# A change to a kernel

A Trainium2 kernel in raw Bass. Each change is traced through the code before it is run; then its result is given, and at the end why.

## The inputs

From the reference program:

~~~python
D_MODEL = 1024
BATCH = 1
SEQ = 512
DEPTH = 2
GRID_W = 64
N_MIXERS = 2
NA_HEADS = 16
NA_HEAD_DIM = D_MODEL // NA_HEADS
NA_KH = 8
NA_KW = 16
DA_HEADS = 8
DA_HEAD_DIM = D_MODEL // (2 * DA_HEADS)
Q_BLOCK = 128
T5_BUCKETS = 32
T5_MAX_DIST = 128
D_FF = 2816
CONV_WIDTH = 3
PLE_DIM = 256
N_NORMS = 5
N_A_LAYERS = (DEPTH + 1) // 2
N_B_LAYERS = DEPTH // 2
EPS = 1e-6
DEPTH_2 = 1
CHUNK = 64
HEAD_DIM = 64
N_MIX_HEADS = D_MODEL // HEAD_DIM
MLA_HEADS = N_MIX_HEADS // 4
RWKV_HEADS = (N_MIX_HEADS - MLA_HEADS) // 2
GDN_HEADS = N_MIX_HEADS - MLA_HEADS - RWKV_HEADS
RWKV_WIDTH = RWKV_HEADS * HEAD_DIM
MLA_WIDTH = MLA_HEADS * HEAD_DIM
GDN_WIDTH = GDN_HEADS * HEAD_DIM
MIX_WIDTH = RWKV_WIDTH + MLA_WIDTH + GDN_WIDTH
RWKV_DECAY_LORA = 64
RWKV_ICLR_LORA = 64
RWKV_GATE_LORA = 128
RWKV_GN_EPS = 64e-5
MLA_NOPE_DIM = 64
MLA_ROPE_DIM = 32
MLA_QK_DIM = MLA_NOPE_DIM + MLA_ROPE_DIM
MLA_V_DIM = HEAD_DIM
MLA_Q_LORA = 256
MLA_KV_LORA = 128
ROPE_BASE = 10000.0
def setup_inputs(seed=0):
    out = dict(first_inputs(seed))
    for name, value in second_inputs(seed + 1).items():
        if name != "x":
            out[name + "_2"] = value
    return out
def setup_inputs(seed=0):
    import zlib
    import numpy as np
    out = dict(_drawn_inputs(seed))
    spreads = {}
    factors = {'t5_table': 3.665,
     'ffn_conv_b': 3.503,
     'rwkv_w2_2': 8.0,
     'rwkv_a0_2': 8.0,
     'rwkv_k_k_2': 2.976,
     'rwkv_k_a_2': 2.774,
     'rwkv_gn_g_2': 8.0,
     'rwkv_gn_b_2': 53.357,
     'mla_q_norm_g_2': 8.0,
     'mla_w_uq_2': 2.777,
     'mla_kv_norm_g_2': 8.0,
     'mla_q_qk_g_2': 8.0,
     'mla_k_qk_g_2': 8.0,
     'gdn_o_norm_g_2': 7.171,
     'ln_ffn_g_2': 4.636,
     'rwkv_r_k_2': 2.807}
    for name, (base, spread) in spreads.items():
        noise = np.random.default_rng([zlib.crc32(name.encode()), seed]).standard_normal(out[name].shape)
        drawn = base * np.exp(spread * noise) if base else spread * noise
        out[name] = jnp.asarray(drawn.astype(out[name].dtype))
    for name, factor in factors.items():
        out[name] = (out[name] * factor).astype(out[name].dtype)
    return out
~~~

## The kernel

This version passes the check below. Parts that the changes do not touch are left out, as marked.

~~~python
import math
from collections import namedtuple
from contextlib import ExitStack
import numpy as np
import concourse.bass as bass
from concourse import mybir
F32 = mybir.dt.float32
F32R = mybir.dt.float32r
I32 = mybir.dt.int32
ALU = mybir.AluOpType
ACT = mybir.ActivationFunctionType
AX = mybir.AxisListType
LN_EXP = "natural_log_exp_and_others"
P = 128
S = 512
TT = S // P
D = 1024
# ... lines 18 to 22 left out
KC = 32
KEY_BASE = [min(max(QC * b - NA_KW // 2, 0), GRID_W - KC) for b in range(NB)]
# ... lines 25 to 33 left out
CHUNK = 64
NCH = S // CHUNK
MIX_T = 3
MLA_HEADS, MLA_QK, MLA_NOPE, MLA_ROPE = 4, 96, 64, 32
# ... lines 38 to 104 left out
MLA_CONSTS = {n: (P * j, P if n != "freq" else 1) for j, n in enumerate(
    ("rope_of0", "rope_of1", "nope_of0", "nope_of1", "same32", "rot4", "rep", "rot_rep", "freq"))}
N_MLA_CONSTS = 8 * P + 1
def mla_constants():
# ... lines 109 to 118 left out
    half = MLA_ROPE // 2
    rot = np.zeros((MLA_ROPE, MLA_ROPE), np.float32)
    for r in range(half):
        rot[half + r, r] = -1.0
        rot[r, half + r] = 1.0
# ... lines 124 to 126 left out
    f = np.float32(10000.0) ** (-np.arange(0, 32, 2, dtype=np.float32) / np.float32(32))
    put("freq", np.tile(f, P // half)[:, None])
    return c
class Program:
# ... lines 131 to 136 stand in the diff
        self.ring = self.sb("ring", [P, RING, BLK * P])
        self.par = self.sb("par", [P, N_PARAMS])
        self.const = self.sb("const", [P, N_CONSTS])
        self.ring_full = [ctx.enter_context(nc.semaphore(f"ring_full{i}")) for i in range(RING)]
        self.chunk_split = ctx.enter_context(nc.semaphore("chunk_split"))
        self.const_loaded = ctx.enter_context(nc.semaphore("const_loaded"))
        self.par_loaded = ctx.enter_context(nc.semaphore("par_loaded"))
        self.x_loaded = [ctx.enter_context(nc.semaphore(f"x_loaded{j}")) for j in range(DT)]
        self.chunk_done = ctx.enter_context(nc.semaphore("chunk_done"))
        self.g = 0
    def c(self, name, rows=slice(0, P)):
        at, n = CONSTS[name]
        return self.const[rows, at:at + n]
    def p(self, name, j=0, rows=slice(0, P)):
        return self.par[rows, PARAMS[name] + j:PARAMS[name] + j + 1]
    def refill(self, sp, n, after=0):
        w = self.dram["weights"]
# ... lines 154 to 165 left out
class Stage:
    def __init__(self, prog, name):
        self.k, self.name, self.sems = prog, name, {}
    def __enter__(self):
        self.ctx = ExitStack()
# ... lines 171 to 179 left out
    def sem(self, name):
        self.sems[name] = self.k.nc.alloc_semaphore(f"{self.name}_{name}")
        return self.sems[name]
    def sb(self, name, shape, dt=F32):
        return self.ctx.enter_context(self.k.nc.sbuf_tensor(f"{self.name}_{name}", shape, dt))
    def ps(self, name, shape):
        return self.ctx.enter_context(self.k.nc.psum_tensor(f"{self.name}_{name}", shape, F32))
class Splitter:
    def __init__(self, k, st, rhs_tiles, rhs_slots=None, slots=SLOTS):
# ... lines 189 to 194 left out
        self.w_rounded, self.rhs_rounded, self.rhs_split = (
            st.sem(n) for n in ("w_rounded", "rhs_rounded", "rhs_split"))
# ... lines 197 to 200 left out
    def round_chunk(self, act, turn, c):
# ... lines 202 to 205 left out
        act.activation(self.w_hi[:, c % self.slots, :], k.ring[:, g % RING, :], ACT.Copy).then_inc(self.w_rounded, 1)
    def split_chunk(self, dve, turn, c):
        k, g = self.k, self.g0 + c
        dve.wait_ge(self.w_rounded, turn * RING + (c + 1))
        dve.tensor_tensor(self.w_lo[:, c % self.slots, :], k.ring[:, g % RING, :], self.w_hi[:, c % self.slots, :].bitcast(F32),
                          ALU.subtract).then_inc(k.chunk_split, 1)
    def round_rhs(self, act, src, slot):
        act.activation(self.hi(slot), src, ACT.Copy).then_inc(self.rhs_rounded, 1)
    def split_rhs(self, dve, src, slot, ready):
        dve.wait_ge(self.rhs_rounded, ready)
        dve.tensor_tensor(self.lo(slot), src, self.hi(slot).bitcast(F32),
                          ALU.subtract).then_inc(self.rhs_split, 1)
    def multiply(self, pe, psum, c, block, rhs_slot, start, stop):
        cols = slice(block * P, block * P + P)
# ... lines 220 to 223 left out
def linker(eng, sem):
    count = [0]
    def link(ins):
        ins.then_inc(sem, 1)
        count[0] += 1
        eng.wait_ge(sem, count[0])
    return link
def load_weights(k, sp, g):
    sp.dma_start(k.ring[:, g, :], k.dram["weights"][g, :, :]).then_inc(k.ring_full[g], 16)
def load_start(k, sp):
    load_weights(k, sp, 0)
    for j in range(DT):
        sp.dma_start(k.X[:, j, :], k.dram["xT"][j * P:j * P + P, :]).then_inc(k.x_loaded[j], 16)
# ... lines 237 to 241 left out
class Front:
    def __init__(self, k, st, splitter, rhs=None, pre=None, ms=None):
        self.k, self.s, self.rhs, self.pre = k, splitter, rhs, pre
        if pre:
            self.ms = ms if ms is not None else st.ps("ms", [P, 2, S])
            self.squared, self.gathered, self.summed, self.lned, self.rstd_done = (
                st.sem(n) for n in ("squared", "gathered", "summed", "lned", "rstd_done"))
    def scalar(self, act):
        k, s = self.k, self.s
        s.round_chunk(act, 0, 0)
        for j in range(DT):
            if self.pre:
                act.activation(s.r_hi[:, j, :], k.X[:, j, :], ACT.Copy, scale=k.p(self.pre, j)).then_inc(s.rhs_rounded, 1)
# ... lines 255 to 258 left out
        if self.pre:
            for j in range(DT):
                act.activation(k.H[:, j, :], k.X[:, j, :], ACT.Square).then_inc(self.squared, 1)
# ... lines 262 to 269 left out
    def vector(self, dve):
        k, s = self.k, self.s
        s.split_chunk(dve, 0, 0)
        for j in range(DT):
            if self.pre:
                dve.wait_ge(s.rhs_rounded, j + 1)
                dve.scalar_tensor_tensor(out=s.r_lo[:, j, :], in0=k.X[:, j, :], scalar=k.p(self.pre, j),
                                         in1=s.r_hi[:, j, :].bitcast(F32), op0=ALU.mult,
                                         op1=ALU.subtract).then_inc(s.rhs_split, 1)
# ... lines 279 to 357 left out
def project(k, name, n_tiles, rhs, evacuation, pre=None):
    with Stage(k, name) as st:
# ... lines 360 to 362 left out
        bank_free = st.sem("bank_free")
# ... lines 364 to 414 left out
def up_down(k, name, n_up, n_down, evacuation, mid, pre):
    with Stage(k, name) as st:
# ... lines 417 to 419 left out
        bank_free, tile_done, added, stored = (st.sem(n) for n in ("bank_free", "tile_done", "added", "stored"))
# ... lines 421 to 434 left out
        with k.nc.Block() as block:
            @block.sync
            def _(sp):
                k.refill(sp, n_up + n_down)
                for o in range(DT):
                    sp.wait_ge(added, o + 1)
                    sp.dma_start(k.dram["outT"][o * P:o * P + P, :], k.X[:, o, :]).then_inc(stored, 16)
# ... lines 442 to 479 left out
            def _(dve):
# ... lines 481 to 490 left out
                for o in range(DT):
                    out_done(dve, o)
                    dve.tensor_tensor(k.X[:, o, :], k.X[:, o, :], out(o), ALU.add).then_inc(added, 1)
# ... lines 494 to 515 left out
def added_out(k):
    def evacuation(st, bank, tile_done, bank_free):
        def vector(dve, turn, j):
            tile_done(dve, turn, j)
            dve.tensor_tensor(k.X[:, turn * 4 + j, :], k.X[:, turn * 4 + j, :], bank(j),
# ... lines 521 to 523 left out
def ffn_in_out(k, layer, mid):
    cw = [PARAMS[f"cw{layer}{j}"] for j in range(3)]
    cb = PARAMS[f"cb{layer}"]
    def evacuation(st, bank, tile_done, bank_free):
        gate, conv, gelu, value = (k.H[:, 2 * n:2 * n + 2, :] for n in range(4))
        step, gelu_done, mid_done = (st.sem(f"ffn{layer}_{n}") for n in ("step", "gelu_done", "mid_done"))
# ... lines 530 to 532 left out
        def vector(dve, turn, j):
# ... lines 534 to 545 left out
            for side, (tap, dst, src) in enumerate(((0, slice(1, S), slice(0, S - 1)), (2, slice(0, S - 1), slice(1, S)))):
# ... lines 547 to 568 left out
        order += [(0, t), (1, t)] + ([(2, t - 1)] if t else [])
    return order + [(2, DT - 1)]
Attention = namedtuple("Attention", "sync tensor vector scalar round_x square_x lo_x gather_x", defaults=(None,) * 4)
def neighborhood(k, st, sp_, banks, sb, rhs, out):
    KEYS = GRID_H * KC
# ... lines 574 to 579 stand in the diff
    e = k.H[:, :, :].rearrange("p (n b) (h j) -> p n (b h) j", n=4, j=KEYS)
    et = sb("et", [P, 2, 2 * NB, P])
    vt = sb("vt", [P, 2 * NB, P])
    nmax, tot, inv = (sb(n, [P, 4, NB]) for n in ("nmax", "tot", "inv"))
    acc = banks[:, 0:3, :]
    s_ps = banks[:, 3:5, :].rearrange("p h (b j) -> p h b j", j=KEYS)
# ... lines 586 to 594 stand in the diff
    def slot(t, h):
        return 2 * (t % 2) + h
    def half(h):
        return slice(64 * h, 64 * h + 64)
    def by_block(x):
        return x.rearrange("p (r b c) -> p b r c", b=NB, c=QC)
    def window(x, b):
        return x.rearrange("p (r c) -> p r c", c=GRID_W)[:, :, KEY_BASE[b]:KEY_BASE[b] + KC]
    def turn_of(t, kind):
        return 3 * t + kind
    def sync(sp):
        def load_bias(t):
            if t >= 2:
                sp.wait_ge(added, 4 * (t - 1))
            for h in range(2):
                sp.dma_start(bias[:, slot(t, h), :, :],
                             k.dram["window_bias"][2 * t + h].rearrange("p (b j) -> p b j", b=NB)).then_inc(bias_loaded[slot(t, h)], 16)
        load_start(k, sp)
        sp.dma_start(k.const[:, :], k.dram["consts"]).then_inc(k.const_loaded, 16)
        load_bias(0)
        load_bias(1)
        for c in range(N):
            sp.wait_ge(k.chunk_split, g0 + c + 1)
            sp.dma_start(k.ring[:, (g0 + c) % RING, :], k.dram["weights"][g0 + c + RING, :, :]).then_inc(
# ... lines 619 to 624 stand in the diff
            if c >= 3:
                pe.wait_ge(evacuated, c - 2)
            pe.wait_ge(k.chunk_split, g0 + c + 1)
            for b in range(DT):
# ... lines 629 to 634 left out
        def mean_square():
            pe.wait_ge(k.const_loaded, 16)
            for j in range(4):
                pe.wait_ge(gathered, j + 1)
                mm = pe.matmul(banks[:, 7, :], k.c("ones"), k.H[:, 2 * j, :], start=j == 0, stop=j == 3)
# ... lines 640 to 652 stand in the diff
            if turn_of(t, h):
                pe.wait_ge(t_free, turn_of(t, h))
            for n in range(2 * NB):
                mm = pe.transpose(t_ps[:, n, :], e[:, slot(t, h), n // 2, (n % 2) * P:(n % 2) * P + P], k.c("ident"))
            mm.then_inc(turned, 1)
        def turn_values(t):
            pe.wait_ge(evacuated, AT[2, t] + 1)
            pe.wait_ge(t_free, turn_of(t, 2))
            for n in range(2 * NB):
                mm = pe.transpose(t_ps[:, n, :], vb[:, t % 2, n // 2, (n % 2) * P:(n % 2) * P + P], k.c("ident"))
            mm.then_inc(turned, 1)
        def weigh(t):
            pe.wait_ge(t_free, turn_of(t, 3))
            pe.wait_ge(out_split, t) if t else pe.wait_ge(rstd_done, 1)
            for b in range(NB):
                for part in range(2):
                    for h in range(2):
                        mm = pe.matmul(o_ps[half(h), b, :], vt[:, 2 * b + part, half(h)], et[:, h, 2 * b + part, :],
                                       start=part == 0, stop=part == 1)
            mm.then_inc(weighed, 1)
# ... lines 673 to 676 left out
        for t in range(PAIRS):
# ... lines 678 to 701 left out
        last = PAIRS - 1
        def wo_part(tile, first, end):
            if first == 0:
                pe.wait_ge(evacuated, N - 2 + tile)
            if tile == 0:
                pe.wait_ge(out_split, end)
# ... lines 708 to 726 left out
    def vector(dve):
        def split(c):
            sp_.split_chunk(dve, 0, c)
        def evacuate(tile):
            kind, t = tile
            c = AT[tile]
            dve.wait_ge(k.chunk_done, g0 + c + 1)
            if t >= 2:
                if kind < 2:
                    dve.wait_ge(scored, 2 * (t - 1))
                else:
                    dve.wait_ge(turned, turn_of(t - 2, 2) + 1)
            if kind == 0:
                dve.tensor_tensor(qb[:, t % 2, :].rearrange("p (b r c) -> p r b c", b=NB, c=QC),
                                  acc[:, c % 3, :].rearrange("p (r b c) -> p r b c", b=NB, c=QC),
                                  k.rstd[:, :].rearrange("p (r b c) -> p r b c", b=NB, c=QC), ALU.mult).then_inc(evacuated, 1)
            elif kind == 1:
                dve.scalar_tensor_tensor(out=kb[:, t % 2, :], in0=acc[:, c % 3, :], scalar=NA_SCALE, in1=k.rstd[:, :],
                                         op0=ALU.mult, op1=ALU.mult).then_inc(evacuated, 1)
            else:
                for b in range(NB):
                    ins = dve.tensor_tensor(vb[:, t % 2, b, :].rearrange("p (r c) -> p r c", c=KC), window(acc[:, c % 3, :], b),
                                            window(k.rstd[:, :], b), ALU.mult)
                ins.then_inc(evacuated, 1)
            split(c + SLOTS)
        def add_bias(t, part):
            for h in range(2):
                dve.wait_ge(scored, 2 * t + part + 1)
                if part == 0:
                    dve.wait_ge(bias_loaded[slot(t, h)], 16 * (t // 2 + 1))
                    if t >= 2:
                        dve.wait_ge(turned, turn_of(t - 2, h) + 1)
                dve.tensor_tensor(e[:, slot(t, h), 2 * part:2 * part + 2, :], s_ps[:, h, :, :],
                                  bias[:, slot(t, h), 2 * part:2 * part + 2, :], ALU.add).then_inc(added, 1)
        def maxima(t):
            for h in range(2):
                dve.wait_ge(added, 4 * t + 3 + h)
                dve.tensor_reduce(nmax[:, slot(t, h), :], e[:, slot(t, h), :, :], AX.X, ALU.max, negate=True).then_inc(maxed, 1)
        def normalise(t):
            for h in range(2):
                dve.wait_ge(exped, NB * (2 * t + h + 1))
                dve.reciprocal(inv[:, slot(t, h), :], tot[:, slot(t, h), :]).then_inc(inverted, 1)
                dve.wait_ge(inverted, 2 * t + h + 1)
                dve.tensor_tensor(e[:, slot(t, h), :, :], e[:, slot(t, h), :, :],
                                  inv[:, slot(t, h), :].unsqueeze(2).broadcast_to([P, NB, KEYS]), ALU.mult).then_inc(normed, 1)
        dve.memset(vt[:, 0:TT, :], 1.0).then_inc(warm_set, 1)
        def heads_lo(t):
# ... lines 774 to 779 stand in the diff
            dve.scalar_tensor_tensor(out=sp_.lo(rhs[j]), in0=k.X[:, j, :], scalar=k.p("g00", j), in1=sp_.hi(rhs[j]).bitcast(F32),
                                     op0=ALU.mult, op1=ALU.subtract).then_inc(sp_.rhs_split, 1)
        split(1)
        split(2)
        for j in range(4):
# ... lines 785 to 788 left out
        for t in range(PAIRS):
            evacuate((0, t))
            if t >= 3:
                heads_lo(t - 3)
            if t == 1:
                add_bias(0, 0)
# ... lines 795 to 806 stand in the diff
            if t == 1:
                normalise(0)
            add_bias(t, 0)
        last = PAIRS - 1
        add_bias(last, 1)
        maxima(last)
        heads_lo(last - 2)
        evacuate((2, last))
        normalise(last)
        heads_lo(last - 1)
        heads_lo(last)
# ... lines 818 to 823 stand in the diff
                for b in range(NB):
                    act.activation(e[:, slot(t, h), b, :], e[:, slot(t, h), b, :], ACT.Exp, bias=nmax[:, slot(t, h), b:b + 1],
                                   accum_out=tot[:, slot(t, h), b:b + 1]).then_inc(exped, 1)
        def weights_out(t, h):
            act.wait_ge(turned, turn_of(t, h) + 1)
            if t:
                act.wait_ge(weighed, t)
            act.activation(et[:, h, :, :], t_ps[:, :, :], ACT.Copy).then_inc(t_free, 1)
        def values_out(t):
            act.wait_ge(turned, turn_of(t, 2) + 1)
            if t:
                act.wait_ge(weighed, t)
            act.activation(vt[:, :, :], t_ps[:, :, :], ACT.Copy).then_inc(t_free, 1)
        def heads_out(t):
            act.wait_ge(weighed, t + 1)
            act.activation(by_block(sp_.hi(out[t])), o_ps.rearrange("p b (r c) -> p b r c", c=QC), ACT.Copy).then_inc(o_out, 1)
        act.dma_start(k.par[:, :], k.dram["params"]).then_inc(k.par_loaded, 16)
        sp_.round_chunk(act, 0, 0)
        act.wait_ge(k.par_loaded, 16)
        for j in range(DT):
            act.wait_ge(k.x_loaded[j], 16)
            act.activation(sp_.hi(rhs[j]), k.X[:, j, :], ACT.Copy, scale=k.p("g00", j)).then_inc(sp_.rhs_rounded, 1)
        sp_.round_chunk(act, 0, 1)
        sp_.round_chunk(act, 0, 2)
        for j in range(DT):
            act.activation(k.H[:, j, :], k.X[:, j, :], ACT.Square).then_inc(squared, 1)
        sp_.round_chunk(act, 0, 3)
        act.preload_act_table_set(LN_EXP)
        act.wait_ge(summed, 1)
        act.activation(k.rstd[:, :], banks[:, 7, :], ACT.Ln, scale=1.0 / D, bias=k.eps[:, 0:1]).then_inc(lned, 1)
        act.wait_ge(lned, 1)
# ... lines 855 to 860 stand in the diff
                weights_out(t - 2, 1)
# ... lines 862 to 867 stand in the diff
                weights_out(0, 1)
            if t >= 2:
                values_out(t - 2)
            if t == 0:
# ... lines 872 to 876 left out
        last = PAIRS - 1
# ... lines 878 to 887 left out
def differential(k, st, sp_, banks, sb, rhs, out, at, rhs_at):
# ... lines 889 to 891 left out
    ORDER = qkv_order()
    AT = {tile: n for n, tile in enumerate(ORDER)}
    LAG_T, LAG_O = 2, 6
    qb, kb, vb = (sb(n, [P, 2, S]) for n in ("qb", "kb", "vb"))
# ... lines 896 to 908 left out
    s_ps = banks[:, 3:5, :]
    t_ps = banks[:, 5, :].rearrange("p (t s) -> p t s", s=P)
    o_ps, m_ps = banks[:, 6, :], banks[:, 7, :]
    (x_squared, gathered, x_summed, lned, rstd_done, evacuated, lam_loaded, prep, lam_exped, scored, added, maxed, exped, inverted,
     halved, mixed, turned, t_free, weighed, o_out, squared, summed, ms_out, rs_done, normed, out_rounded, out_split) = (st.sem(f"da_{n}") for n in (
         "x_squared", "gathered", "x_summed", "lned", "rstd_done", "evacuated", "lam_loaded", "prep", "lam_exped", "scored", "added",
         "maxed", "exped", "inverted", "halved", "mixed", "turned", "t_free", "weighed", "o_out", "squared", "summed", "ms_out",
         "rs_done", "normed", "out_rounded", "out_split"))
    rel_loaded = [st.sem(f"da_rel_loaded{n}") for n in range(2)]
# ... lines 918 to 930 left out
    def half(m):
        return slice(64 * m, 64 * m + 64)
    def sync(sp, buffers_free):
        def load_rel(h):
            if h >= 2:
                sp.wait_ge(added, TT * (h - 1))
            sp.dma_start(rel[:, h % 2, :], k.dram["t5_rel"][h, :, :]).then_inc(rel_loaded[h % 2], 16)
        for c in range(N):
            if c == FIRST:
                buffers_free(sp)
                sp.dma_start(lam[:, :, :], bass.AP(k.dram["da_lambda"].tensor, 0, [[0, P], [1, 256]])).then_inc(lam_loaded, 16)
# ... lines 942 to 944 left out
            sp.dma_start(k.ring[:, (g0 + c) % RING, :], k.dram["weights"][g0 + c + RING, :, :]).then_inc(
# ... lines 946 to 948 left out
    def tensor(pe, wo):
# ... lines 950 to 957 left out
        def blocks(first, last):
            for n in range(first, last):
                c, b = divmod(n, DT)
                if b == 0:
                    if c > FIRST:
                        pe.wait_ge(evacuated, c - 2)
# ... lines 964 to 972 left out
        def score(n):
            h, i = divmod(n, TT)
            if i == 0:
                pe.wait_ge(evacuated, AT[1, h] + 1)
            if n:
                pe.wait_ge(added, n)
            for m in range(2):
                mm = pe.matmul(s_ps[:, m, :], qb[half(m), h % 2, i * P:i * P + P], kb[half(m), h % 2, :], start=True, stop=True)
            mm.then_inc(scored, 1)
        def turn_weights(n):
            pe.wait_ge(mixed, n + 1)
            if n:
                pe.wait_ge(t_free, turn_w(n))
            for t in range(TT):
                mm = pe.transpose(t_ps[:, t, :], w[:, n % 2, t * P:t * P + P], k.c("ident"))
            mm.then_inc(turned, 1)
        def turn_values(h):
            pe.wait_ge(evacuated, AT[2, h] + 1)
            pe.wait_ge(t_free, turn_v(h))
            for t in range(TT):
                mm = pe.transpose(t_ps[:, t, :], vb[:, h % 2, t * P:t * P + P], k.c("ident"))
            mm.then_inc(turned, 1)
        def weigh(n):
            h, i = divmod(n, TT)
            pe.wait_ge(t_free, max(turn_w(n), turn_v(h)) + 1)
            if i == 0 and h:
                pe.wait_ge(o_out, h)
            for t in range(TT):
                mm = pe.matmul(o_ps[:, i * P:i * P + P], vt[:, t, :], wt[:, n % LAG_O, t, :], start=t == 0, stop=t == TT - 1)
            mm.then_inc(weighed, 1)
# ... lines 1003 to 1006 left out
        def wo_part(tile, first, end):
            if first == 0:
                pe.wait_ge(evacuated, N - 2 + tile)
            if tile == 0:
                pe.wait_ge(out_split, end)
# ... lines 1012 to 1045 left out
    def vector(dve):
# ... lines 1047 to 1049 left out
        def evacuate(c):
            kind, h = ORDER[c]
            dve.wait_ge(k.chunk_done, g0 + c + 1)
            if h >= 2:
                if kind < 2:
                    dve.wait_ge(scored, TT * (h - 1))
                else:
                    dve.wait_ge(turned, turn_v(h - 2) + 1)
            dst = (qb, kb, vb)[kind][:, h % 2, :]
            dve.scalar_tensor_tensor(out=dst, in0=bank(c), scalar=1.0 if kind else 64 ** -0.5, in1=k.rstd[:, :],
                                     op0=ALU.mult, op1=ALU.mult).then_inc(evacuated, 1)
            split(c + SLOTS)
        def add_bias(n):
            h, i = divmod(n, TT)
            dve.wait_ge(scored, n + 1)
# ... lines 1065 to 1068 left out
            dve.tensor_tensor(e[:, n % 2, :, :], s_ps, rel[:, h % 2, at:at + S].unsqueeze(1).broadcast_to([P, 2, S]),
                              ALU.add).then_inc(added, 1)
            dve.wait_ge(added, n + 1)
            dve.tensor_reduce(nmax[:, n % 2, :], e[:, n % 2, :, :], AX.X, ALU.max, negate=True).then_inc(maxed, 1)
# ... lines 1073 to 1077 left out
        def mix(n):
            dve.wait_ge(inverted, 2 * n + 2)
            dve.wait_ge(halved, n + 1)
            if n >= 2:
                dve.wait_ge(turned, turn_w(n - 2) + 1)
            dve.scalar_tensor_tensor(out=w[:, n % 2, :], in0=e[:, n % 2, 1, :], scalar=inv[:, n % 2, 1:2],
                                     in1=e[:, n % 2, 0, :], op0=ALU.mult, op1=ALU.add).then_inc(mixed, 1)
        def norm(h):
            dve.wait_ge(rs_done, h + 1)
            dve.scalar_tensor_tensor(out=heads[:, h % 2, :], in0=heads[:, h % 2, :], scalar=subg[:, 0:1], in1=ms[:, h % 2, :],
                                     op0=ALU.mult, op1=ALU.mult).then_inc(normed, 1)
        def heads_lo(h):
            dve.wait_ge(out_rounded, h + 1)
            dve.tensor_tensor(sp_.lo(out[h]), heads[:, h % 2, :], sp_.hi(out[h]).bitcast(F32), ALU.subtract).then_inc(out_split, 1)
        dve.wait_ge(lam_loaded, 16)
        link(dve.tensor_tensor(lprod[:, :, :], lam[:, 0:4:2, :], lam[:, 1:4:2, :], ALU.mult))
        link(dve.tensor_reduce(lsum[:, :], lprod[:, :, :], AX.X, ALU.add))
        dve.wait_ge(rstd_done, 1)
        for n in range(NBLK + 1):
            if n == 0:
# ... lines 1098 to 1100 left out
                link(dve.tensor_tensor(nlam[:, 1:2], lexp[:, 1:2], lexp[:, 0:1], ALU.subtract))
# ... lines 1102 to 1111 left out
            if n >= 13 and n % TT == 1:
                norm((n - 13) // TT)
            if n >= 15 and n % TT == 3:
                heads_lo((n - 15) // TT)
        for h in range((NBLK - 13) // TT + 1, DA_HEADS):
            norm(h)
            heads_lo(h)
    def scalar(act):
        def round_ahead(c):
            sp_.round_chunk(act, 0, at + c + SLOTS)
        def weights_out(n):
            act.wait_ge(turned, turn_w(n) + 1)
            if n >= LAG_O:
                act.wait_ge(weighed, n - LAG_O + 1)
            act.activation(wt[:, n % LAG_O, :, :], t_ps, ACT.Copy).then_inc(t_free, 1)
        def values_out(h):
            act.wait_ge(turned, turn_v(h) + 1)
            if h:
                act.wait_ge(weighed, TT * h)
            act.activation(vt[:, :, :], t_ps, ACT.Copy).then_inc(t_free, 1)
        def scale_half(n):
            act.wait_ge(inverted, 2 * n + 1)
            act.activation(e[:, n % 2, 0, :], e[:, n % 2, 0, :], ACT.Copy, scale=inv[:, n % 2, 0:1]).then_inc(halved, 1)
# ... lines 1135 to 1139 left out
        def head_out(h):
            act.wait_ge(weighed, TT * (h + 1))
            if h >= 2:
                act.wait_ge(summed, h - 1)
                act.wait_ge(out_split, h - 1)
            act.activation(heads[:, h % 2, :], o_ps, ACT.Copy).then_inc(o_out, 1)
            act.wait_ge(o_out, h + 1)
            act.activation(sq[:, h % 2, :], heads[:, h % 2, :], ACT.Square).then_inc(squared, 1)
        def round_head(h):
            act.wait_ge(normed, h + 1)
            act.activation(sp_.hi(out[h]), heads[:, h % 2, :], ACT.Copy).then_inc(out_rounded, 1)
        def rsqrt(h):
            act.wait_ge(summed, h + 1)
            if h >= 2:
                act.wait_ge(normed, h - 1)
# ... lines 1155 to 1185 left out
    def round_x(act, j):
        act.activation(sp_.hi(rhs[j]), k.X[:, j, :], ACT.Copy, scale=k.p("g10", j)).then_inc(sp_.rhs_rounded, 1)
    def square_x(act, j):
        act.activation(k.H[:, j, :], k.X[:, j, :], ACT.Square).then_inc(x_squared, 1)
    def lo_x(dve, j):
        dve.wait_ge(sp_.rhs_rounded, rhs_at + j + 1)
        dve.scalar_tensor_tensor(out=sp_.lo(rhs[j]), in0=k.X[:, j, :], scalar=k.p("g10", j), in1=sp_.hi(rhs[j]).bitcast(F32),
                                 op0=ALU.mult, op1=ALU.subtract).then_inc(sp_.rhs_split, 1)
# ... lines 1194 to 1199 left out
def layer_tail(k, st, sp_, banks, pt, sb, layer, wo_slot, one, two, att, nxt):
    QKV = LAYER_CHUNKS * layer
    WO, PA, UP, DOWN, PB, GATE = (QKV + n for n in (24, 32, 33, 33 + 2 * FT, 33 + 3 * FT, 34 + 3 * FT))
    RHS = LAYER_RHS * layer
# ... lines 1204 to 1211 left out
             "m_low", "m_high", "pb_done", "pb_out", "pre_done", "gated", "prod_done", "gate_added")
    s = {n: st.sem(f"tail{layer}_{n}") for n in names}
    g0 = k.g
    down_bank = [4, 5, 6, 7, 0, 1, 2, 3]
# ... lines 1216 to 1221 stand in the diff
    def out(o):
        return banks[:, down_bank[o], :]
    def chunk_done(eng, c):
        eng.wait_ge(k.chunk_done, g0 + c + 1)
# ... lines 1226 to 1237 left out
    def slot(norm, j):
        return (up_slot, gate_slot)[norm][j]
    ev = ffn_in_out(k, layer, mid)(st, up_bank, up_done, s["bank_free"])
    def sync(sp, pt_free=None, buffers_free=None):
        if pt_free:
            pt_free(sp)
        sp.dma_start(pt[:, :, :], k.dram["pT"][layer].rearrange("(t p) s -> p t s", p=P)).then_inc(s["pt_loaded"], 16)
        att.sync(sp, buffers_free) if buffers_free else att.sync(sp)
        k.refill(sp, GATE + DT - WO, WO)
    def tensor(pe):
# ... lines 1248 to 1266 left out
        def first_tiles(at, norm, bank):
            for b in range(DT):
                pe.wait_ge(sp_.rhs_split, RHS + (DT if norm == 0 else 2 * DT + FT) + b + 1)
                for j in range(FIRST):
                    if b == 0:
                        weights(at + j)
                    mm = sp_.multiply(pe, bank(j), at + j, b, slot(norm, b), b == 0, b == DT - 1)
# ... lines 1274 to 1298 left out
        wo(pe, FIRST, 3 if layer else 0, DT)
# ... lines 1300 to 1363 left out
    def scalar(act):
        def round_embedding(at):
            for b in range(PLE_T):
                act.activation(sp_.hi(at[b]), pt[:, b, :], ACT.Copy).then_inc(s["pt_rounded"], 1)
# ... lines 1368 to 1372 left out
        def embedding_out(f):
            proj_done(act, f)
            if f < 4:
                act.activation(proj_a[:, f, :], banks[:, pa_bank[f], :], ACT.Copy).then_inc(s["pa_out"], 1)
            else:
                act.activation(proj_b[:, f - 4, :], banks[:, pb_bank[f - 4], :], ACT.Copy).then_inc(s["pb_out"], 1)
        def normed(norm, j):
            act.wait_ge(s["added"], DT * norm + j + 1)
            act.activation(sp_.hi(slot(norm, j)), k.X[:, j, :], ACT.Copy, scale=k.p(gains[norm][1], j)).then_inc(sp_.rhs_rounded, 1)
            act.activation(k.H[:, j, :], k.X[:, j, :], ACT.Square).then_inc(s["squared"], 1)
# ... lines 1383 to 1385 left out
        for j in range(DT):
            chunk_done(act, WO + j)
            act.activation(k.H[:, j, :], banks[:, j % 4, :], ACT.Square).then_inc(s["wo_squared"], 1)
            act.activation(m[:, j, :], banks[:, j % 4, :], ACT.Copy).then_inc(s["wo_out"], 1)
# ... lines 1390 to 1393 left out
        for j in range(DT):
            normed(0, j)
# ... lines 1396 to 1413 left out
        for o in range(4, DT):
            act.activation(m[:, o, :], out(o), ACT.Copy).then_inc(s["m_high"], 1)
# ... lines 1416 to 1419 left out
        for j in range(DT):
            normed(1, j)
# ... lines 1422 to 1444 left out
    def vector(dve):
        def split_embedding(at, n):
            for b in range(PLE_T):
                dve.wait_ge(s["pt_rounded"], n + b + 1)
                dve.tensor_tensor(sp_.lo(at[b]), pt[:, b, :], sp_.hi(at[b]).bitcast(F32),
                                  ALU.subtract).then_inc(s["pt_split"], 1)
        def lo(norm, j):
            dve.wait_ge(sp_.rhs_rounded, RHS + (DT if norm == 0 else 2 * DT + FT) + j + 1)
            dve.scalar_tensor_tensor(out=sp_.lo(slot(norm, j)), in0=k.X[:, j, :], scalar=k.p(gains[norm][1], j),
                                     in1=sp_.hi(slot(norm, j)).bitcast(F32), op0=ALU.mult,
                                     op1=ALU.subtract).then_inc(sp_.rhs_split, 1)
        def post_norm(norm, third):
            dve.wait_ge(s["r1_done"], norm + 1)
            for j in range(DT + 1):
                if j < DT:
                    dve.scalar_tensor_tensor(out=m[:, j, :], in0=m[:, j, :], scalar=k.p(gains[norm][0], j), in1=k.rstd[:, :],
                                             op0=ALU.mult, op1=ALU.mult).then_inc(s["scaled"], 1)
                if j:
# ... lines 1463 to 1468 stand in the diff
                dve.wait_ge(s["squared"], DT * norm + j + 1)
                if j > 1:
                    dve.wait_ge(s["gathered"], (DT - 1) * norm + j - 1)
                dve.tensor_tensor(k.H[:, 0, :], k.H[:, 0, :], k.H[:, j, :], ALU.add).then_inc(s["gathered"], 1)
            sp_.split_chunk(dve, 0, third + 2)
            sp_.split_chunk(dve, 0, third + 3)
            dve.wait_ge(s["rstd_done"], norm + 1)
        def add_gated(f):
# ... lines 1477 to 1480 left out
            dve.tensor_tensor(k.X[:, f, :], k.X[:, f, :], prod[:, f % 2, :], ALU.add).then_inc(s["gate_added"], 1)
# ... lines 1482 to 1540 left out
def layers(k):
    with Stage(k, "l") as st:
# ... lines 1543 to 1551 left out
        def under(prefix, ctx):
            return lambda name, shape, dt=F32: ctx.enter_context(k.nc.sbuf_tensor(f"{prefix}_{name}", shape, dt))
        wo_slots = [pairs[0] + rest, pairs[1] + rest]
        with ExitStack() as ctx:
            na_sb = under("na", ctx)
# ... lines 1557 to 1559 left out
        with ExitStack() as ctx:
            da_sb = under("da", ctx)
            second = differential(k, st, sp_, banks, da_sb, pairs[0] + more_slots(da_sb), wo_slots[1], LAYER_CHUNKS, LAYER_RHS)
        with ExitStack() as ctx:
            tail0 = layer_tail(k, st, sp_, banks, pt, under("tail0", ctx), 0, wo_slots[0], pairs[0], pairs[1], first, second)
        with ExitStack() as ctx:
            tail1 = layer_tail(k, st, sp_, banks, pt, under("tail1", ctx), 1, wo_slots[1], pairs[1], pairs[0], second, None)
# ... lines 1567 to 1596 left out
def mixer_inputs(k, pi, kr, bi, ki, pc, rows2, cols):
    order = in2_order()
    shifted = [c for c in range(IN_T) if order[c] not in (MISC, G_GATE, G_GATE + 1, G_GATE + 2, M_Q, M_Q + 1, M_KV)]
    with Stage(k, "in2") as st:
# ... lines 1601 to 1612 left out
        hr = slice(64, 70)
# ... lines 1614 to 1616 left out
        names = ("bank_free", "raw_done", "copied", "mixed", "conv", "lora_loaded", "prep", "chain", "tanh_done", "sigmoid_done", "lora_done",
                 "gates", "kk0_done", "cum", "kk_squared", "exps", "ss_done", "ln_done", "rn_done", "rk_done", "factored", "bs_done",
                 "lg_done", "gate_out", "bonus_out", "beta_done", "silued", "g_squared", "g_ss_done", "g_ln_done", "g_rn_done", "normed",
                 "x_done", "e_done", "l_done", "gc_done", "gl_done", "rows_done", "cols_ps", "cols_done")
        s = {n: st.sem(n) for n in names}
# ... lines 1622 to 1628 left out
        with k.nc.Block() as block:
# ... lines 1630 to 1633 left out
            def _(pe):
                def low_rank(i):
# ... lines 1636 to 1640 left out
                    pe.matmul(bank_a, lora(0, slice(0, 64), i), pi[0:64, R_WA, :], start=True, stop=True).then_inc(s["lora_done"], 1)
                    pe.matmul(bank_b, lora(0, slice(64, 128), i), pi[64:128, R_WA, :], start=True, stop=True).then_inc(s["lora_done"], 1)
# ... lines 1643 to 1651 left out
                def gate(i):
# ... lines 1653 to 1656 left out
                    pe.matmul(bank_d, lora(1, slice(0, P), i), pi[:, R_G, :], start=True, stop=True).then_inc(s["lg_done"], 1)
# ... lines 1658 to 1664 left out
                def columns():
# ... lines 1666 to 1669 left out
                    for kind, row in enumerate((gc, beta, egc, gl)):
# ... lines 1671 to 1877 left out
                        dve.tensor_tensor(pi[:, G_Q + n, :], pi[:, G_Q + n, :], sqs[n % 3], ALU.mult).then_inc(s["normed"], 1)
# ... lines 1879 to 1907 left out
def chunk_operators(k, pi, bi, kr, ki, mt, n0, pc, el, rows, cols):
# ... lines 1909 to 1911 left out
    PAIRS = 2 * MIX_T
    with Stage(k, "ops") as st:
# ... lines 1914 to 1958 left out
        def half(h):
            return slice(64 * h, 64 * h + 64)
# ... lines 1961 to 1966 left out
        with k.nc.Block() as block:
# ... lines 1968 to 2201 left out
            def _(act):
                def queries(i):
# ... lines 2204 to 2325 left out
            def _(dve):
# ... lines 2327 to 2415 left out
                def qm_out(i):
# ... lines 2417 to 2421 left out
                    if delta(i):
                        dve.wait_ge(s["rows_out"], 2 * (i - MIX_T) + 1)
                        queries = ki[:, i - MIX_T, :].rearrange("p (t c l) -> p t c l", c=2, l=CHUNK)
                    else:
                        queries = kr[:, i, :, 1, :].rearrange("p t (c l) -> p t c l", c=2)
# ... lines 2427 to 2475 left out
        self.key = [bi[:, j, :] for j in range(3)]
# ... lines 2477 to 2479 left out
def recurrence(k, mt, n0, qt, y0, pi, la):
# ... lines 2481 to 2483 left out
    with Stage(k, "rec") as st:
        state = st.sb("state", [P, NCH, NP, CHUNK])
        s_ps = st.ps("s_ps", [P, 2, S])
# ... lines 2487 to 2594 left out
def mixer_tail(k, pi, y, la):
    with Stage(k, "mt") as st:
# ... lines 2597 to 2604 left out
                 "weighed", "tile_a", "tile_b", "added", "lat_ln", "lat_rs")
# ... lines 2606 to 2613 left out
        q, key = la.q, la.key
        r32 = slice(0, MLA_ROPE)
        misc = pi[r32, MISC, :]
        s_ps, t_ps, o_ps = a[:, 0:2, :], a[:, 2:4, :], ms[:, 1:3, :]
# ... lines 2618 to 2925 left out
                        dve.tensor_tensor(x, x, nrs[at], ALU.mult).then_inc(s["normed"], 1)
# ... lines 2927 to 3038 left out
def hybrid(k):
    with ExitStack() as ctx:
        def sb(name, shape):
            return ctx.enter_context(k.nc.sbuf_tensor(name, shape, F32))
# ... lines 3043 to 3048 left out
        with ExitStack() as ctx2:
            def sb2(name, shape):
                return ctx2.enter_context(k.nc.sbuf_tensor(name, shape, F32))
# ... lines 3052 to 3058 left out
            la = Latent(pi, bi, ki, kr, ctx.enter_context(k.nc.psum_tensor("la_ms", [P, 3, S], F32)))
# ... lines 3060 to 3078 left out
def lay_out(i):
# ... lines 3080 to 3133 left out
    key = np.array(KEY_BASE)[None, :, None, None] + np.arange(KC)[None, None, None, :]
# ... lines 3135 to 3140 left out
    half = T5_BUCKETS // 2
# ... lines 3142 to 3158 left out
def kernel(**inputs):
# ... lines 3160 to 3163 left out
    dram = {n: nc.dram_tensor(n, a.shape, mybir.dt.from_np(a.dtype), kind="ExternalInput").ap()
            for n, a in arrays.items()}
    dram["outT"] = nc.dram_tensor("outT", (D, S), F32, kind="ExternalOutput").ap()
# ... lines 3167 to 3169 left out
~~~

## The check

Each version is built for the chip and then run in the instruction-level simulator with its race detector on. The run must end, and the outputs must be finite and agree with the reference within bounds. A version can fail by a data race, a semaphore race, a deadlock, NaN or inf, wrong values, a read of memory that it has not written, or a refusal by the build. The simulator fills memory that was never written with NaN and refuses most reads of bytes that still belong to an earlier tile.

## Change 1, to the kernel above

~~~diff
--- before.py
+++ after.py
@@ -131,6 +131,8 @@
     def __init__(self, nc, ctx, dram):
         self.nc, self.dram = nc, dram
         self.sb = lambda name, shape, dt=F32: ctx.enter_context(nc.sbuf_tensor(name, shape, dt))
+        with ExitStack() as under:
+            self.qk_hi = under.enter_context(nc.sbuf_tensor("qk_hi", [P, 4, S], F32R))
         self.X = self.sb("X", [P, DT, S])
         self.H = self.sb("H", [P, DT, S])
         self.rstd = self.sb("rstd", [P, S])
@@ -574,6 +576,9 @@
     PAIRS = NA_HEADS // 2
     AT = {tile: n for n, tile in enumerate(qkv_order())}
     N = 3 * DT
+    qh, kh = k.qk_hi[:, 0:2, :], k.qk_hi[:, 2:4, :]
+    with ExitStack() as under:
+        ql, kl = (under.enter_context(k.nc.sbuf_tensor(f"na_{n}", [P, 2, S], F32R)) for n in ("ql", "kl"))
     qb, kb = (sb(n, [P, 2, S]) for n in ("qb", "kb"))
     vb = sb("vb", [P, 2, NB, KEYS])
     bias = sb("bias", [P, 4, NB, KEYS])
@@ -586,9 +591,9 @@
     t_ps = banks[:, 5:7, :].rearrange("p h (n q) -> p (h n) q", q=P)
     o_ps = banks[:, 7, :].rearrange("p (b q) -> p b q", q=P)
     (squared, gathered, summed, lned, rstd_done, evacuated, scored, added, maxed, exped, inverted, normed, turned, t_free,
-     weighed, o_out, out_split) = (st.sem(f"na_{n}") for n in (
+     weighed, o_out, out_split, qk_rounded, qk_split) = (st.sem(f"na_{n}") for n in (
          "squared", "gathered", "summed", "lned", "rstd_done", "evacuated", "scored", "added", "maxed", "exped", "inverted",
-         "normed", "turned", "t_free", "weighed", "o_out", "out_split"))
+         "normed", "turned", "t_free", "weighed", "o_out", "out_split", "qk_rounded", "qk_split"))
     bias_loaded = [st.sem(f"na_bias_loaded{n}") for n in range(4)]
     warm_set = st.sem("na_warm_set")
     g0 = k.g
@@ -619,6 +624,9 @@
                 k.ring_full[(g0 + c) % RING], 16)
             if c >= 7 and c % 3 == 1:
                 load_bias(c // 3)
+        sp.wait_ge(scored, 2 * PAIRS)
+        for j in range(4):
+            sp.dma_start(k.X[:, j, :], k.dram["xT"][j * P:j * P + P, :]).then_inc(k.x_loaded[j], 16)
     def tensor(pe, wo):
         def chunk(tile, middle=None):
             c = AT[tile]
@@ -640,13 +648,15 @@
             mm.then_inc(summed, 1)
         def scores(t, part):
             if part == 0:
-                pe.wait_ge(evacuated, AT[1, t] + 1)
+                pe.wait_ge(qk_split, 2 * t + 2)
             if t or part:
                 pe.wait_ge(added, 4 * t + 2 * part)
             for b in range(2):
+                queries = slice((2 * part + b) * P, (2 * part + b + 1) * P)
                 for h in range(2):
-                    mm = pe.matmul(s_ps[:, h, b, :], qb[half(h), t % 2, (2 * part + b) * P:(2 * part + b + 1) * P],
-                                   window(kb[half(h), t % 2, :], 2 * part + b), start=True, stop=True)
+                    for n, (q, key) in enumerate(((qh, kh), (qh, kl), (ql, kh))):
+                        mm = pe.matmul(s_ps[:, h, b, :], q[half(h), t % 2, queries], window(key[half(h), t % 2, :], 2 * part + b),
+                                       start=n == 0, stop=n == 2)
             mm.then_inc(scored, 1)
         def turn_weights(t, h):
             pe.wait_ge(normed, 2 * t + h + 1)
@@ -774,6 +784,12 @@
             dve.wait_ge(o_out, t + 1)
             dve.tensor_tensor(by_block(sp_.lo(out[t])), o_ps.rearrange("p b (r c) -> p b r c", c=QC),
                               by_block(sp_.hi(out[t])).bitcast(F32), ALU.subtract).then_inc(out_split, 1)
+        def queries_lo(t):
+            dve.wait_ge(qk_rounded, 2 * t + 1)
+            dve.tensor_tensor(ql[:, t % 2, :], qb[:, t % 2, :], k.X[:, t % 2, :], ALU.subtract).then_inc(qk_split, 1)
+        def keys_lo(t):
+            dve.wait_ge(qk_rounded, 2 * t + 2)
+            dve.tensor_tensor(kl[:, t % 2, :], kb[:, t % 2, :], k.X[:, 2 + t % 2, :], ALU.subtract).then_inc(qk_split, 1)
         split(0)
         for j in range(DT):
             dve.wait_ge(sp_.rhs_rounded, j + 1)
@@ -795,12 +811,14 @@
             if t >= 2:
                 add_bias(t - 1, 1)
                 maxima(t - 1)
+            queries_lo(t)
             evacuate((1, t))
             if t == 1:
                 add_bias(0, 1)
                 maxima(0)
             if t >= 2:
                 normalise(t - 1)
+            keys_lo(t)
             if t == 0:
                 continue
             evacuate((2, t - 1))
@@ -818,6 +836,12 @@
     def scalar(act):
         def round_ahead(tile):
             sp_.round_chunk(act, 0, AT[tile] + SLOTS)
+        def round_queries(t):
+            act.wait_ge(evacuated, AT[0, t] + 1)
+            act.activation(qh[:, t % 2, :], qb[:, t % 2, :], ACT.Copy).then_inc(qk_rounded, 1)
+        def round_keys(t):
+            act.wait_ge(evacuated, AT[1, t] + 1)
+            act.activation(kh[:, t % 2, :], kb[:, t % 2, :], ACT.Copy).then_inc(qk_rounded, 1)
         def exponentials(t):
             for h in range(2):
                 act.wait_ge(maxed, 2 * t + h + 1)
@@ -855,6 +879,7 @@
         act.activation(k.rstd[:, :], k.rstd[:, :], ACT.Exp, scale=-0.5).then_inc(rstd_done, 1)
         for t in range(PAIRS):
             round_ahead((0, t))
+            round_queries(t)
             if t == 2:
                 weights_out(0, 0)
             if t >= 3:
@@ -862,6 +887,7 @@
             if t >= 2:
                 exponentials(t - 1)
             round_ahead((1, t))
+            round_keys(t)
             if t == 1:
                 exponentials(0)
             if t == 2:
@@ -1216,6 +1242,7 @@
     pa_bank = [4, 5, 7, 0]
     pb_bank = [5, 6, 7, 0]
     gate_bank = [1, 2, 3, 5, 6, 7, 4, 5]
+    x_back = (32, 0)[layer]
     gains = [(f"g{layer}1", f"g{layer}2"), (f"g{layer}3", f"g{layer}4")]
     def up_bank(j):
         return banks[:, 4 + j if j < 2 else j % 4, :]
@@ -1463,6 +1490,8 @@
                     lo(norm, j - 1)
                 if j < DT:
                     dve.wait_ge(s["scaled"], DT * norm + j + 1)
+                    if norm == 0 and j < 4 and x_back:
+                        dve.wait_ge(k.x_loaded[j], x_back)
                     dve.tensor_tensor(k.X[:, j, :], k.X[:, j, :], m[:, j, :], ALU.add).then_inc(s["added"], 1)
             sp_.split_chunk(dve, 0, third + 1)
             for j in range(1, DT):
~~~

### Trace

**Step 1. The hunks in order.**
- `Program.__init__`: `qk_hi` [P, 4, S] F32R is allocated inside `with ExitStack() as under` and released at once. `X` is allocated next.
- `neighborhood` head: `qh`, `kh` are views of `qk_hi` rows 0:2 and 2:4. `ql`, `kl` [P, 2, S] F32R are allocated and released before `qb`, `kb`.
- Two new semaphores: `qk_rounded`, `qk_split`.
- `sync`: after `scored >= 16`, `X[:, 0:4]` is reloaded and `x_loaded[j]` gains 16 more.
- `scores`: the wait on `evacuated` becomes `qk_split >= 2t+2`. There are three accumulating matmuls per (b, h) into `s_ps` (banks 3, 4).
- New `queries_lo`, `keys_lo` on DVE, reading `k.X[:, t % 2, :]` and `k.X[:, 2 + t % 2, :]`; each is called once per t.
- New `round_queries`, `round_keys` on ACT, writing `qh`, `kh`; each is called once per t.
- `layer_tail`: `x_back = (32, 0)[layer]`, and `post_norm` waits `x_loaded[j] >= 32` for norm 0, j < 4, layer 0.

**Step 2. Which bytes does `qk_hi` share?** It takes 4·512·4 = 8192 bytes per partition and is freed before `X` (8 rows of 2048 bytes) is allocated. The diff reads `k.X[:, t % 2, :]` as the rounded queries and `k.X[:, 2 + t % 2, :]` as the rounded keys, then reloads rows 0 to 3. All of that presumes `qk_hi` row n lies on `X` row n. The mapping is consistent: `qh[:, s]` is row s and `kh[:, s]` is row 2+s.

**Step 3. Which bytes do `ql`, `kl` share?** Both are entered in one stack, 4096 bytes each, and freed. `qb` and `kb`, 4096 bytes each, follow in the same order. So `ql` lies on `qb` and `kl` on `kb`, and `queries_lo` is an in-place subtraction with the same pattern for input and output. SBUF use therefore does not grow.

**Step 4. Is the first write of `qh` ordered after the earlier readers of `X`?** `round_queries(0)` waits `evacuated >= AT[0,0]+1 = 1`.
- DVE readers: `evacuate((0,0))` is issued after the eight `scalar_tensor_tensor(... in0=k.X[:, j, :])`. It waits `chunk_done`, whose matmuls consume the lo halves that those instructions produce. The PE wait for the lo halves inside `chunk` is left out.
- ACT readers: the `Square` reads of `X` feed `squared`, `gathered`, `summed`, `lned` and `rstd_done`, and ACT itself executes `act.wait_ge(lned, 1)` before the t loop.

The rounded rhs lives in `sp_.hi(rhs[j])`, not in `X`, so later chunks do not need rows 0 to 3.

**Step 5. Semaphore counts.** ACT increments `qk_rounded` in the order q0, k0, q1, k1, and so on. Query t gives 2t+1 and key t gives 2t+2, which match the DVE waits. DVE increments `qk_split` to 2t+1 in `queries_lo(t)` and 2t+2 in `keys_lo(t)`. `keys_lo(0)` stands above `if t == 0: continue`, so it runs. PE waits 2, 4, … 16 for t = 0 … 7. `scored` gains 2 per t and ends at 16 = `2 * PAIRS`. Each semaphore has one incrementing engine.

**Step 6. Does the removed PE wait lose anything?** `qk_split >= 2t+2` follows `keys_lo(t)`, then `qk_rounded >= 2t+2`, then `evacuated >= AT[1,t]+1`. The old condition is implied.

**Step 7. Slot reuse at t = 2 and t = 7.** `evacuate((0,2))` waits `scored >= 2`, so both parts of `scores(0)` have finished reading slot 0 of all four tensors. `round_queries(2)` follows through `evacuated`. The read of `X[:, 0]` in `queries_lo(0)` precedes `qk_split >= 2`, which precedes `scores(0)`. For t = 7 the wait is `scored >= 12`, which covers t = 5. The chain holds.

**Step 8. Deadlock?**
- `queries_lo(t)` needs `round_queries(t)`. On ACT only `round_ahead((0,t))` and trip t−1 stand before it, and DVE has already issued `evacuate((0,t))` and `split`.
- `keys_lo(t)` needs `round_keys(t)`, which stands after `weights_out(t-2, 1)` and `exponentials(t-1)`. The latter needs `maxima(t-1)`, which DVE issues before `queries_lo(t)`.
- At t = 1, `round_keys(1)` precedes `exponentials(0)`, and `maxima(0)` precedes `keys_lo(1)`.
- `weights_out(0,0)` at t = 2 needs `normalise(0)`, issued in DVE trip 1.

The PE order (lines 678 to 701) is left out. No cycle shows in the printed lines.

**Step 9. PSUM groups.** For each (b, h) the order is start, middle, stop, back to back. The next start in the same bank (b = 1) clears bits only after the b = 0 group has finished. The Trainium skill, PSUM — Partial Sum Buffer, states that a first matmul clears bits and leaves data, so the 256 columns of b = 0 survive. Operands start at partition 0 or 64 on both sides, as before, and the window keeps runs of 32 columns.

**Step 10. The reload.** The DMA waits `scored >= 16`, after the last PE read of `qh` and `kh` and, through `qk_split >= 16`, after the last DVE read. `x_loaded[j]` goes from 16 to 32. The first wait at 16 was consumed before any score. `post_norm` waits 32 before `X += m` for j < 4. `normed(0, j)` waits `added`, and `lo(0, j-1)` waits `rhs_rounded`. The layer-0 input equals `xT`, so the values would be right.

**Step 11. Who writes, under each name, the bytes first read?** Trip t = 0 is taken in execution order.
- `round_queries(0)` reads `qb[:, 0]`, written under `qb` by `evacuate((0,0))`. It writes under the name `qk_hi`, a released tensor, onto bytes that the DMA filled under `X`. From then on, the last writer of those 2048 bytes is `qk_hi`.
- `queries_lo(0)` then reads `k.X[:, 0, :]`. No write under the name `X` lies between the two, since the reload comes only after `scored >= 16`.

This is a read, through `X`, of bytes that hold another tensor's data. The stated simulator rule refuses most reads of bytes that belong to another tile. It occurs on every schedule, because `qk_rounded >= 1` forces the order. Should the two tensors not overlap, the subtraction would use raw input instead and values would be wrong, but step 2 points to overlap.

**Step 12. Remaining reads.** PE reads `qh` and `kh` under `qk_hi` and `ql`, `kl` under their own names, each written under that name first. `qb` is rewritten by `evacuate` before `round_queries(2)` reads it. `keys_lo(0)` repeats the step 11 pattern on row 2. F32R outputs from ACT and DVE into SBUF are 4-byte and aligned. The Trainium skill does not say whether the build accepts instructions on released tensors.

**Step 13. Weighing.** Counts, ordering, PSUM flags and the reload close. The cross-name read in `queries_lo(0)` is present on every schedule and comes first. A build refusal for released tensors ranks below it as merely possible. A pass would need the simulator to track ownership by address alone, in which case `dve.wait_ge(qk_rounded, 2 * t + 1)` would order the access. The forecast is a refused read of `k.X[:, 0, :]` holding `qk_hi` data.

Verdict before the run: it reads memory that it has not written, or goes out of bounds (chance of passing: 33 in 100).

### Result

The version read memory that it had not written, or went out of bounds.

~~~text
RuntimeError: Attempt to read data for sbuf tensor X (id: 7) accessed memory that's potentially conflicting with
  - qk_hi (line 135, 
~~~

## Trying a fix

Step 11 found this fault. Tensor X (id 7) is the name in k.X[:, t % 2, :], and qk_hi, allocated on line 135 of the failing version, is the owner that round_queries made; the message is cut after that line number. Step 12 names the twin in keys_lo.

~~~diff
--- before.py
+++ after.py
@@ -787,8 +787,8 @@
         def queries_lo(t):
             dve.wait_ge(qk_rounded, 2 * t + 1)
-            dve.tensor_tensor(ql[:, t % 2, :], qb[:, t % 2, :], k.X[:, t % 2, :], ALU.subtract).then_inc(qk_split, 1)
+            dve.tensor_tensor(ql[:, t % 2, :], qb[:, t % 2, :], qh[:, t % 2, :].bitcast(F32), ALU.subtract).then_inc(qk_split, 1)
         def keys_lo(t):
             dve.wait_ge(qk_rounded, 2 * t + 2)
-            dve.tensor_tensor(kl[:, t % 2, :], kb[:, t % 2, :], k.X[:, 2 + t % 2, :], ALU.subtract).then_inc(qk_split, 1)
+            dve.tensor_tensor(kl[:, t % 2, :], kb[:, t % 2, :], kh[:, t % 2, :].bitcast(F32), ALU.subtract).then_inc(qk_split, 1)
         split(0)
         for j in range(DT):
~~~

Both subtractions now read the rounded halves under the name that wrote them, with the bitcast that split_rhs already uses. Addresses, waits, counts and space stay the same, and X is read again only after the reload writes it. The remaining risk is a fault hidden until now: a left-out reader of X rows 0 to 3 before the reload, or a refusal over ql and kl lying on qb and kb. Both seem unlikely. Chance of passing: 83 in 100.

The patched version passed the check.

The pass confirms that reading the rounded halves under `qk_hi` clears the refusal, and that no second fault lay behind it in the simulator; the patched version was not run on a chip. If the rows coincide, as inferred, the patch changes only the name under which the same bytes are read, so it quiets the check and leaves the program's work as it was. It adds no order and gives up no part of the change. No run tested the two lines apart, so the `keys_lo` line is not proven alone.

## Why change 1 failed

The deciding rule comes from the message and the stated check: the simulator refuses most reads under one tensor's name of bytes last written under another's, this subtraction's read of `X` among them. Before the change no released tensor shared these bytes, and the scores read `qb` and `kb` under the names that `evacuate` wrote. The waits on `qk_rounded` order write and read in both versions. If row n of `qk_hi` lies on row n of `X`, both forms address the same bytes, and a chip would not be harmed by this read (not run).

On a chip. Only the checker objects to this; by the code and the pages no harm to the result on a chip follows (not run).

The trace in hindsight. Step 11, the deciding step, held. The result settles step 2's overlap, step 12's doubt (the build accepts instructions on released tensors) and step 13's doubt (ownership does not go by address alone). Row-for-row alignment in step 2 was inferred from the diff; the message shows overlap only. Step 3's overlap of `ql`, `kl` with `qb`, `kb` was inferred from allocation order. Steps 4 and 8 rested partly on left-out PE lines; the patched version keeps that code and ends in the simulator without race or deadlock.

To carry over. When two SBUF tensors share bytes, check for every read of the shared bytes that their last write was made under the tensor name that the read uses; a correct semaphore order does not satisfy the simulator's ownership check.
